# A change to a kernel

A Trainium2 kernel in Tile for eight cores. Each change is traced through the code before it is run; then its result is given, and at the end why.

## The inputs

From the reference program:

~~~python
D_MODEL = 1024
BATCH = 1
SEQ = 512
DEPTH = 1
CHUNK = 64
Q_BLOCK = 128
HEAD_DIM = 64
ROT_DIM = HEAD_DIM // 4
ROPE_THETA = 500000.0
RMS_EPS = 1e-6
A_HEADS = 4
A_QK_DIM = HEAD_DIM
A_V_DIM = 2 * HEAD_DIM
A_WIDTH = A_HEADS * A_V_DIM
B_HEADS = 8
B_QK_DIM = HEAD_DIM
B_LATENT = 128
B_OUT_DIM = HEAD_DIM
B_WIDTH = B_HEADS * B_OUT_DIM
IDX_HEADS = 8
IDX_DIM = 64
IDX_TOPK_MAX = 256
MIX_WIDTH = A_WIDTH + B_WIDTH
IN_SIZES = (A_HEADS * A_QK_DIM, A_HEADS * A_QK_DIM, A_HEADS * A_QK_DIM, A_HEADS * A_QK_DIM,
            A_HEADS * A_V_DIM,
            B_HEADS * B_QK_DIM, B_QK_DIM, B_LATENT, IDX_HEADS * IDX_DIM, IDX_DIM, IDX_HEADS)
N_IN = sum(IN_SIZES)
N_EXPERTS = 32
TOP_K = 4
D_FF = D_MODEL
SWIGLU_LIMIT = 7.0
SWIGLU_ALPHA = 1.702
EXPERT_BLOCK = 256
kernel_name = "hybrid_diffattn_dsa_moe_block"
_drawn_inputs = setup_float32
def setup_float32(seed: int = 0) -> dict:
    key = jax.random.key(0)
    ks = jax.random.split(key, 24)
    def nrm(k, shape, scale):
        return jax.random.normal(k, shape, jnp.float32) * scale
    D = D_MODEL
    return {
        "x": nrm(ks[0], (BATCH, SEQ, D), 1.0),
        "c": nrm(ks[1], (BATCH, D), 1.0),
        "norm1_g": 1.0 + nrm(ks[2], (DEPTH, D), 0.02),
        "norm2_g": 1.0 + nrm(ks[3], (DEPTH, D), 0.02),
        "w_ada": nrm(ks[4], (DEPTH, D, 6 * D), D ** -0.5),
        "b_ada": nrm(ks[5], (DEPTH, 6 * D), 0.02),
        "w_in": nrm(ks[6], (DEPTH, D, N_IN), D ** -0.5),
        "w_out": nrm(ks[7], (DEPTH, MIX_WIDTH, D), MIX_WIDTH ** -0.5),
        "a_q_norm_g": 1.0 + nrm(ks[8], (DEPTH, A_QK_DIM), 0.02),
        "a_k_norm_g": 1.0 + nrm(ks[9], (DEPTH, A_QK_DIM), 0.02),
        "a_lambda": nrm(ks[10], (DEPTH, 4, A_QK_DIM), 0.1),
        "a_sub_g": 1.0 + nrm(ks[11], (DEPTH, A_V_DIM), 0.02),
        "b_q_norm_g": 1.0 + nrm(ks[12], (DEPTH, B_QK_DIM), 0.02),
        "b_k_norm_g": 1.0 + nrm(ks[13], (DEPTH, B_QK_DIM), 0.02),
        "b_kv_norm_g": 1.0 + nrm(ks[14], (DEPTH, B_LATENT), 0.02),
        "b_w_uv": nrm(ks[15], (DEPTH, B_HEADS, B_LATENT, B_OUT_DIM), B_LATENT ** -0.5),
        "router_w": nrm(ks[16], (DEPTH, D, N_EXPERTS), D ** -0.5),
        "router_b": nrm(ks[17], (DEPTH, N_EXPERTS), 0.01),
        "w_gate": nrm(ks[18], (DEPTH, N_EXPERTS, D, D_FF), D ** -0.5),
        "b_gate": nrm(ks[19], (DEPTH, N_EXPERTS, D_FF), 0.01),
        "w_up": nrm(ks[20], (DEPTH, N_EXPERTS, D, D_FF), D ** -0.5),
        "b_up": nrm(ks[21], (DEPTH, N_EXPERTS, D_FF), 0.01),
        "w_down": nrm(ks[22], (DEPTH, N_EXPERTS, D_FF, D), D_FF ** -0.5),
        "b_down": nrm(ks[23], (DEPTH, N_EXPERTS, D), 0.01),
    }
def setup_float32(seed=0):
    import zlib
    import numpy as np
    out = dict(_drawn_inputs(seed))
    spreads = {}
    factors = {'a_q_norm_g': 5.706,
     'a_k_norm_g': 6.586,
     'b_q_norm_g': 8.0,
     'b_k_norm_g': 8.0,
     'b_kv_norm_g': 4.006,
     'router_b': 3.878,
     'b_gate': 28.45,
     'b_up': 35.23,
     'b_down': 31.874,
     'norm2_g': 2.901,
     'a_sub_g': 6.411}
    for name, (base, spread) in spreads.items():
        noise = np.random.default_rng([zlib.crc32(name.encode()), seed]).standard_normal(out[name].shape)
        drawn = base * np.exp(spread * noise) if base else spread * noise
        out[name] = __import__('jax').numpy.asarray(drawn.astype(out[name].dtype))
    for name, factor in factors.items():
        out[name] = (out[name] * factor).astype(out[name].dtype)
    return out
def setup_inputs():
    return {k: jnp.asarray(v).astype(jnp.bfloat16) for k, v in setup_float32(0).items()}
~~~

## The kernel

This version passes the check below. Parts that the changes do not touch are left out, as marked.

~~~python
import math
import numpy as np
import ml_dtypes
import concourse.bass as bass
import concourse.tile as tile
from concourse import mybir
BF = mybir.dt.bfloat16
F16 = mybir.dt.float16
F32 = mybir.dt.float32
I32 = mybir.dt.int32
AF = mybir.ActivationFunctionType
OP = mybir.AluOpType
AX = mybir.AxisListType
GROUPS = [list(range(8))]
EPS = 1e-6
NEG = -1.0e9
def input_shard_spec():
    s8 = ("core_a", "core_b", "hbm")
    return {
        "x": (None, s8, None),
        "w_ada": (None, None, s8),
        "b_ada": (None, s8),
# ... lines 23 to 32 left out
    pos = np.arange(512, dtype=np.float64)
# ... lines 34 to 75 left out
def kernel(tc, ins, outs):
# ... lines 77 to 85 left out
    V, S, T, P, Y = nc.vector, nc.scalar, nc.tensor, nc.gpsimd, nc.sync
    mm = T.matmul
    def bc(ap, n):
        return ap.unsqueeze(2).to_broadcast([ap.shape[0], ap.shape[1], n])
    def bm(ap, n):
        return ap.unsqueeze(1).to_broadcast([ap.shape[0], n, ap.shape[1]])
    def allgather(dst, src, pattern, stream=None):
        with tc.collective(replica_groups=GROUPS, shared_outs=[dst], sems=1, stream=stream) as cc:
            (r,) = cc.sems
            cc.remote_dma_broadcast_einops(dst, src, remote_sem=r, repeat=pattern)
            trig = cc.last_trigger
            cc.wait_inc(r, 16, acquire=[dst])
        return trig
    def alltoall(dst, src, pattern, stream=None):
        with tc.collective(replica_groups=GROUPS, shared_outs=[dst], sems=1, stream=stream) as cc:
            (r,) = cc.sems
            cc.remote_dma_broadcast_einops(dst, src, remote_sem=r, rearrange=pattern)
            cc.wait_inc(r, 16, acquire=[dst])
    ENG = mybir.EngineType
    SYNC = mybir.DependencyInfo(mybir.DependencyClass.Sync, mybir.DependencyReason.DATA)
    def after(load, other):
        tc.add_manual_dep(load.ins, other.ins.name, SYNC, reason="the send goes first")
    RING = 12
    with tc.sbuf_pool(name="cst", bufs=1) as cp, tc.sbuf_pool(name="ring", bufs=RING) as rp, \
            tc.psum_pool(name="ps", bufs=8) as pp, tc.sbuf_pool(name="late", bufs=1) as pl:
        def bank(dt=F32, n=512):
            return pp.tile([128, n], dt, name="bank", tag="bank")
        def view(ps, n):
            return ps[:, 0:64 * n].rearrange("p (c t) -> p c t", t=64)
        def unit():
            return rp.tile([128, 8, 512], BF, name="u", tag="u")
        pid = Y.partition_id()
        pc = cp.tile([128, 314], F32, name="pc")
        mrow = cp.tile([1, 512], BF, name="mrow")
        c16 = cp.tile([128, 256], F16, name="c16")
        cbf = cp.tile([128, 640], BF, name="cbf")
        id16, rot16 = c16[:, 0:128], c16[:, 128:256]
        idb, blkb, upb, repb = cbf[:, 0:128], cbf[:, 128:256], cbf[:, 256:384], (cbf[:, 384:512], cbf[:, 512:640])
        ctab, stab, mcol, sel, idf = pc[:, 0:64], pc[:, 64:128], pc[:, 128:132], pc[:, 132:136], pc[:, 136:264]
        anti, want = pc[0:49, 264:313], pc[0:1, 313:314]
        onesb = cp.tile([128, 128], BF, name="onesb")
        epst = cp.tile([128, 1], F32, name="epst")
        modall = cp.tile([128, 8, 6], F32, name="modall")
        ebias = cp.tile([128, 96], F32, name="ebias")
        x1T = cp.tile([128, 8, 64], F32, name="x1T")
        md = modall[:].rearrange("p r f -> p (r f)")
        hall = cp.tile([128, 8, 8, 64], BF, name="hall")
        gall = cp.tile([32, 8, 64], F32, name="gall")
        h2 = pl.tile([128, 8, 64], F32, name="h2")
        h2h = pl.tile([128, 8, 64], F16, name="h2h")
        h2l = pl.tile([128, 8, 64], F16, name="h2l")
        h2b = pl.tile([128, 8, 64], BF, name="h2b")
        lgs = pl.tile([64, 4, 32], F32, name="lgs")
        v8r = pl.tile([64, 8], F32, name="v8r")
        nm = pl.tile([64, 4], F32, name="nm")
        gown = pl.tile([32, 64], F32, name="gown")
        rows2 = pl.tile([96, 128], BF, name="rows2")
        rotf = cp.tile([128, 128], F32, name="rotf")
        rw = pl.tile([128, 8, 32], BF, name="rw")
        rb = pl.tile([1, 32], BF, name="rb")
        dum = pl.tile([128, 1], F32, name="dum")
        dall = pl.tile([128, 8, 1], F32, name="dall")
        def rsq(dst, src, inv_n, tmp):
            S.activation(tmp, src, AF.Ln, bias=epst[:src.shape[0], :], scale=inv_n)
            S.activation(dst, tmp, AF.Exp, scale=-0.5)
        units = {}
        wgv = ins["w_gate"][0].rearrange("e (k p) n -> e p k n", p=128)
        wuvv = ins["w_up"][0].rearrange("e (k p) n -> e p k n", p=128)
        wdv = ins["w_down"][0].rearrange("e (k p) n -> e p k n", p=128)
        order = []
        def ghalf(e, hf):
            order.append(("g", e, hf))
            order.append(("u", e, hf))
# ... lines 159 to 164 left out
        def load_unit(dep=None):
            kind, e, hf = key = order.pop(0)
            u = unit()
            src = {"g": wgv, "u": wuvv, "d": wdv}[kind]
            i = Y.dma_start(out=u[:], in_=src[e, :, :, 512 * hf:512 * hf + 512])
            if dep is not None:
                after(i, dep)
            units[key] = u
        wrk = {ENG.PE, ENG.Activation, ENG.DVE, ENG.SP}
        with tc.manual_schedule(engines=wrk), tc.sbuf_pool(name="pa", bufs=1) as pa, tc.sbuf_pool(name="pw", bufs=1) as pw:
            xt = pa.tile([64, 1024], BF, name="xt")
            rowc = pa.tile([8, 128], BF, name="rowc")
            rows1 = pa.tile([22, 128], BF, name="rows1")
            rows3 = pa.tile([6, 128], BF, name="rows3")
            wuv = pa.tile([128, 8, 64], BF, name="wuv")
            lamv = pa.tile([128, 256], BF, name="lamv")
            def rowsof(ap, n):
                return ap.rearrange("o (r q) -> (o r) q", q=n)
            S.preload_act_table_set("natural_log_exp_and_others")
# ... lines 184 to 186 left out
            zrow = pa.tile([1, 256], BF, name="zrow")
# ... lines 188 to 192 left out
            def adav(k):
                u = ada[0 if k < 4 else 1][:].rearrange("p a b -> p (a b)")
                return u[:, (k % 4) * 768:(k % 4) * 768 + 768]
            def ldada(g_):
                Y.dma_start(out=ada[g_][:].rearrange("p a b -> p (a b)")[:, 0:3072].rearrange("p (k n) -> p k n", n=768),
                            in_=wav[:, 4 * g_:4 * g_ + 4, :])
# ... lines 199 to 211 left out
            wv_ = ins["w_in"][0].rearrange("(k p) n -> p k n", p=128)
            def ld(dst, lo, hi, dep=None):
                i = Y.dma_start(out=dst, in_=wv_[:, :, lo:hi])
                if dep is not None:
                    after(i, dep)
# ... lines 217 to 219 left out
            Y.dma_start(out=mrow[:], in_=mrd[bass.ds(pid, 1), :])
            def warm(n, dep=None):
                ps = bank()
                for i in range(n):
                    w_ = mm(ps[:], lhsT=idb, rhs=cbf[:, 0:512], start=True, stop=True)
                    if dep is not None and i == 0:
                        after(w_, dep)
            tp = bank(BF)
            T.transpose(tp[:, 0:8], rowc[:], idb[0:8, 0:8])
            csl = pa.tile([128, 8], F32, name="csl")
            sl = pa.tile([128, 8], F32, name="sl")
            sl2 = pa.tile([128, 8], F32, name="sl2")
            shl = pa.tile([128, 8, 2], F16, name="shl")
# ... lines 233 to 242 left out
            xr = pa.tile([64, 1024], F32, name="xr")
            ssx = pa.tile([64, 1], F32, name="ssx")
            rx = pa.tile([64, 4], F32, name="rx")
# ... lines 246 to 259 left out
            cols = cp.tile([128, 28], F32, name="cols")
# ... lines 261 to 264 left out
            mown = pa.tile([128, 6], F32, name="mown")
# ... lines 266 to 282 left out
            gq = pa.tile([128, 4], F32, name="gq")
            V.tensor_scalar(gq[:], cols[:, 22:26], 0.125, None, OP.mult)
            gsub = pa.tile([128, 1], F32, name="gsub")
            V.tensor_scalar(gsub[:], cols[:, 26:27], 0.8, None, OP.mult)
            gkv = cols[:, 27:28]
            idf2 = pa.tile([128, 64], F32, name="idf2")
            V.tensor_tensor(idf2[:], repb[0][:, 0:64], repb[1][:, 0:64], OP.add)
            ikp = pa.tile([128, 2, 64], F16, name="ikp")
            qih = pa.tile([128, 4, 128], F16, name="qih")
            qil = pa.tile([128, 4, 128], F16, name="qil")
            qbd = pa.tile([128, 8, 128], F16, name="qbd")
            qbl = pa.tile([128, 8, 128], F16, name="qbl")
# ... lines 295 to 298 left out
            blkf = pa.tile([128, 128], F32, name="blkf")
            V.tensor_copy(blkf[:], blkb)
            onesf = pa.tile([128, 1], F32, name="onesf")
            V.memset(onesf[:], 1.0)
            ikall = pa.tile([128, 2, 8, 64], F16, name="ikall")
            kall = pa.tile([128, 10, 8, 64], F16, name="kall")
            vall = pa.tile([128, 5, 8, 64], F16, name="vall")
            kp = pa.tile([128, 10, 64], F16, name="kp")
            vp = pa.tile([128, 5, 64], F16, name="vp")
            g1c = pa.tile([128, 8], F32, name="g1c")
            V.scalar_tensor_tensor(g1c[:], md[:, 8:16], 1.0, n1g, OP.add, OP.mult)
            hT = [pa.tile([128, 4, 64], F32, name="hT%d" % i) for i in range(2)]
            hhi = [pa.tile([128, 4, 64], F16, name="hhi%d" % i) for i in range(2)]
            hlo = [pa.tile([128, 4, 64], F16, name="hlo%d" % i) for i in range(2)]
# ... lines 313 to 319 left out
            V.tensor_tensor(hlo[1][:], hT[1][:], hhi[1][:], OP.subtract)
            def proj(dst, w, col, m, hs):
                n = len(hs) * 8
                i = 0
                for h in hs:
                    for k in range(8):
                        mm(dst, lhsT=w[:, k, col:col + m], rhs=h[k // 4][:, k % 4, :], start=(i == 0), stop=(i == n - 1))
                        i += 1
            def ropemm(raw, nch):
                rp_ = bank()
                mm(rp_[:, 0:nch * 64], lhsT=rotf[:], rhs=raw, start=True, stop=True)
                return view(rp_, nch)
            def sbuf(ps, nch, eng=None):
                raw = pw.tile([128, nch, 64], F32, name="raw%d" % nch)
                S.copy(raw[:], view(ps, nch))
                return raw[:]
            def sumsq(ps, nch, ones, dt=F32):
                sq = pw.tile([128, 5 if dt == F32 else 8, 64], dt, name="sq%d" % (dt == F32), tag="sq%d" % (dt == F32))
                S.activation(sq[:, 0:nch], ps, AF.Square)
                ss = bank()
                mm(ss[:, 0:nch * 64], lhsT=ones, rhs=sq[:, 0:nch], start=True, stop=True)
                return view(ss, nch)
            def rstd(ssv, nch, inv_n):
                ln = pw.tile([128, 5, 64], F32, name="ln")
                rs = pw.tile([128, 5, 64], F32, name="rs")
                rsq(rs[:, 0:nch], ssv, inv_n, ln[:, 0:nch])
                return rs
# ... lines 347 to 352 left out
            i1 = pa.tile([128, 64], F32, name="i1")
            i2 = pa.tile([128, 64], F32, name="i2")
# ... lines 355 to 383 left out
            t1 = pw.tile([128, 5, 64], F32, name="t1")
            t2 = pw.tile([128, 5, 64], F32, name="t2")
# ... lines 386 to 392 left out
            wsel = pa.tile([128, 4], F32, name="wsel")
# ... lines 394 to 397 left out
            wdg = pa.tile([128, 4, 64], F32, name="wdg")
# ... lines 399 to 401 left out
            rels = {}
            def halves(ap, h):
                return ap.rearrange("p (r h t) -> p r h t", h=2, t=32)[:, :, h, :]
            def sc_qk(j):
                ps = bank()
                for i, (a, b) in enumerate(((qih, 0), (qih, 1), (qil, 0))):
                    mm(ps[:], lhsT=a[:, j, :], rhs=ikall[:, b], start=(i == 0), stop=(i == 2))
                rels[j] = pw.tile([128, 512], F32, name="rel%d" % j, tag="rel%d" % j)
                S.activation(rels[j][:], ps[:], AF.Relu)
            def sc_w(j):
                for h in range(2):
                    mm(sph[64 * h:64 * h + 64, :], lhsT=wdg[:, j, :], rhs=halves(rels[j][:], h), start=False, stop=(j == 3))
            mm(sph, lhsT=onesb[0:1, :], rhs=halves(mrow[:], 0), start=True, stop=False)
            sqk = pw.tile([128, 512], F32, name="sqk", tag="rel3")[:, 0:320].rearrange("p (c t) -> p c t", t=64)
# ... lines 416 to 424 left out
            kn = pw.tile([128, 5, 64], F32, name="kn")
# ... lines 426 to 432 left out
            t1 = pw.tile([128, 5, 64], F32, name="t1")
            t2 = pw.tile([128, 5, 64], F32, name="t2")
# ... lines 435 to 444 left out
            sc0 = pa.tile([128, 256], F32, name="sc0")
            S.copy(sc0[:], sph)
            ROUNDS = 11
            wka = pa.tile([128, 256], F32, name="wka")
            wkb = pa.tile([128, 256], F32, name="wkb")
            selb = pa.tile([128, 256], BF, name="selb")
            lst = pa.tile([128, 8 * ROUNDS], F32, name="lst")
            lts = pa.tile([49, 128], F32, name="lts")
            mgd = pa.tile([128, 49], F32, name="mgd")
            thr = pa.tile([128, 1], F32, name="thr")
            cnt = pa.tile([128, 1], F32, name="cnt")
            bad = pa.tile([1, 1], I32, name="bad")
            fulla, fullb = xr[:, 0:512], xr[:, 512:1024]
            def topk():
                cur = sph
                for r in range(ROUNDS):
                    v8 = lst[:, 8 * r:8 * r + 8]
                    yield V.max(v8, cur)
                    nxt = wka if r % 2 == 0 else wkb
                    if r < ROUNDS - 1:
                        yield V.match_replace(nxt[:], v8, cur, -3.0e38)
                    cur = nxt[:]
            def topk_end1():
                lt = bank()
                T.transpose(lt[0:49, 0:128], lst[:, 39:88], idf)
                V.tensor_copy(lts[:, 0:64], lt[0:49, 64:128])
                V.tensor_copy(lts[:, 64:128], lt[0:49, 0:64])
            def topk_end1b():
                rv = bank()
                mm(rv[:, 0:49], lhsT=lts[:], rhs=anti, start=True, stop=True)
                V.tensor_tensor(mgd[:], rv[:, 0:49], lst[:, 39:88], OP.min)
                V.tensor_reduce(thr[:], mgd[:], AX.X, OP.max)
                V.tensor_scalar(thr[:], thr[:], 0.5 * NEG, None, OP.max)
                V.tensor_scalar(wka[:], sc0[:], thr[:, 0:1], 0.0, OP.is_ge, OP.add, accum_out=cnt[:])
            def topk_end2():
                tot = bank()
                mm(tot[0:1, 0:1], lhsT=cnt[:], rhs=onesf[:], start=True, stop=True)
                V.tensor_scalar(selb[:], sc0[:], thr[:, 0:1], NEG, OP.is_lt, OP.mult)
                V.tensor_scalar(bad[:], tot[0:1, 0:1], want, None, OP.not_equal)
# ... lines 484 to 503 left out
            def step(n):
                for _ in range(n):
                    i = next(tk, None)
                    if i is not None:
                        last[0] = i
            def qproj(u, cs, ps):
                for c in cs:
                    proj(view(ps, 4)[:, c, :], u, 128 * c, 128, both)
            def qfin1(gi, psq, rs):
                kn = pw.tile([128, 512], F32, name="qkn%d" % (gi // 2), tag="rel%d" % (gi // 2))[:, 0:256].rearrange("p (c t) -> p c t", t=64)
                V.scalar_tensor_tensor(kn, psq, gq[:, gi:gi + 1], rs[:, 0:4], OP.mult, OP.mult)
                t1 = pw.tile([128, 512], F32, name="qt%d" % (gi // 2), tag="rel%d" % (2 + gi // 2))[:, 0:256].rearrange("p (c t) -> p c t", t=64)
                P.tensor_tensor(t1, kn, bm(ctab, 4), OP.mult)
                return t1, ropemm(kn, 4)
            def qfin2(half, t1, rpv):
                t2 = pw.tile([128, 4, 64], F32, name="qu%d" % half, tag="qu")
                V.tensor_tensor(t2[:], rpv, bm(stab, 4), OP.mult)
                P.tensor_tensor(t1, t1, t2[:], OP.add)
                for hf in range(2):
                    pr, cr = slice(64 * hf, 64 * hf + 64), slice(64 * hf, 64 * hf + 64)
                    S.copy(qbd[pr, 4 * half:4 * half + 4, cr], t1[pr])
                    P.tensor_tensor(qbl[pr, 4 * half:4 * half + 4, cr], t1[pr], qbd[pr, 4 * half:4 * half + 4, cr], OP.subtract)
# ... lines 526 to 552 left out
            lp = pa.tile([128, 2, 64], F32, name="lp")
            l2 = pa.tile([128, 2], F32, name="l2")
            neglam = pa.tile([128, 1], F32, name="neglam")
            lv = lamv[:].rearrange("p (a b d) -> p a b d", a=2, b=2)
            wuvs = pa.tile([128, 512], F16, name="wuvs")
# ... lines 558 to 564 left out
            vtok = pa.tile([128, 4, 512], F16, name="vtok")
            vb = pa.tile([128, 4, 512], F16, name="vb")
            g2c = pa.tile([128, 8], F32, name="g2c")
            P.tensor_scalar(g2c[:], md[:, 32:40], 1.0, None, OP.add)
            P.tensor_tensor(g2c[:], g2c[:], n2g, OP.mult)
            lgc = pa.tile([64, 32], F32, name="lgc")
            rc2 = pa.tile([64, 2], F32, name="rc2")
            shf = pa.tile([128, 8], F16, name="shf")
            shr = pa.tile([128, 8], F32, name="shr")
            shb = pa.tile([128, 2, 8, 64], F16, name="shb")
# ... lines 575 to 578 left out
            mx = pa.tile([128, 8], F32, name="mx")
            sm = pa.tile([128, 8], F32, name="sm")
            rc = pa.tile([128, 8], F32, name="rc")
            dg = pa.tile([128, 8, 128], F16, name="dg")
            pj = {}
            def vtokens(kb):
                tp = bank(F16, 512)
                for c in range(4):
                    T.transpose(tp[:, 128 * c:128 * c + 128], vall[:, c, 2 * kb:2 * kb + 2, :], id16)
                S.copy(vtok[:, kb, :], tp[:, 0:512])
            def vlat(kb):
                ps = bank()
                mm(ps[:], lhsT=vall[:, 4, 2 * kb:2 * kb + 2, :], rhs=wuvs[:], start=True, stop=True)
                S.copy(vb[:, kb, :], ps[:])
            def scores(j):
                ps = bank()
                kc = min(j, 4)
                mm(ps[:], lhsT=qbd[:, j, :], rhs=kall[:, kc], start=True, stop=False)
                mm(ps[:], lhsT=qbd[:, j, :], rhs=kall[:, 5 + kc], start=False, stop=False)
                if j < 4:
                    mm(ps[:], lhsT=onesb[0:1, :], rhs=mrow[:], start=False, stop=False)
                mm(ps[:], lhsT=qbl[:, j, :], rhs=kall[:, kc], start=False, stop=(j < 4))
                return ps
            def rowmax(j, ps):
                V.tensor_reduce(mx[:, j:j + 1], ps[:], AX.X, OP.max, negate=True)
            def expo(j, ps):
                p = pw.tile([128, 512], F16, name="p%d" % (j % 4))
                S.activation(p[:], ps[:], AF.Exp, bias=mx[:, j:j + 1], accum_out=sm[:, j:j + 1])
                pj[j] = p
            def diag(j):
                V.reciprocal(rc[:, j:j + 1], sm[:, j:j + 1])
                if 2 <= j < 4:
                    V.tensor_scalar(dg[:, j, :], id16, rc[:, j:j + 1], neglam[:, 0:1], OP.mult, OP.mult)
                else:
                    V.tensor_scalar(dg[:, j, :], id16, rc[:, j:j + 1], None, OP.mult)
            def transmm(js):
                ps = bank()
                for kb in range(4):
                    for i, j in enumerate(js):
                        mm(ps[:, 128 * kb:128 * kb + 128], lhsT=pj[j][:, 128 * kb:128 * kb + 128], rhs=dg[:, j, :],
                           start=(i == 0), stop=(i == len(js) - 1))
                return ps
            def transev(ps, nm_, eng):
                pt = pw.tile([128, 4, 128], F16, name=nm_, tag=nm_)
                dst = pt[:].rearrange("p a b -> p (a b)")
                if eng is S:
                    S.copy(dst, ps[:])
                else:
                    V.tensor_copy(dst, ps[:])
                return pt
            abA = pa.tile([128, 4, 64], F16, name="abA")
            abB = [pa.tile([128, 2, 64], F16, name="abB%d" % i) for i in range(2)]
# ... lines 631 to 668 left out
            for half in range(2):
                mm(mps[half][:, 0:256], lhsT=onesb[0:1, :], rhs=zrow[:], start=True, stop=False)
            def outp(src, ks, sp):
                for half in range(2):
                    for dch in range(4):
                        for i, k in enumerate(ks):
                            mm(view(mps[half], 4)[:, dch, :], lhsT=uo[half][:, k, 128 * dch:128 * dch + 128], rhs=src[:, i, :],
                               start=False, stop=(sp and k == ks[-1] and dch == 3))
# ... lines 677 to 710 left out
            sq = pw.tile([128, 8, 64], BF, name="sqx", tag="sq0")
            ss = bank()
            sc = bank()
            xg = [pw.tile([128, 512], F32, name="xg%d" % i, tag="rel%d" % i)[:, 0:256].rearrange("p (c t) -> p c t", t=64) for i in range(2)]
            mx1 = pw.tile([128, 512], F32, name="mx1", tag="rel2")[:, 0:256].rearrange("p (c t) -> p c t", t=64)
# ... lines 716 to 728 left out
            r2 = pa.tile([128, 2, 64], F32, name="r2")
# ... lines 730 to 763 left out
        with tc.manual_schedule(engines=moe), tc.sbuf_pool(name="pm", bufs=1) as pm:
            while order:
                load_unit(tr_g)
            iot = pm.tile([128, 256], BF, name="iot")
            P.iota(iot[:], pattern=[[1, 256]], base=1, channel_multiplier=0, allow_small_or_imprecise_dtypes=True)
            xe = [pm.tile([128, 8, 256], BF, name="xe%d" % i) for i in range(2)]
            gt = [pm.tile([128, 8, 256], BF, name="gt%d" % i) for i in range(2)]
            ut = pm.tile([128, 8, 256], BF, name="ut")
            th = pm.tile([128, 8, 256], BF, name="th")
            ty = [pm.tile([128, 8, 256], BF, name="ty%d" % i) for i in range(2)]
            y = [pm.tile([128, 2, 1024], BF, name="y%d" % i) for i in range(3)]
            pt = [pm.tile([128, 2, 512], BF, name="ptm%d" % i) for i in range(4)]
            pe = [pm.tile([128, 4, 256], BF, name="pe%d" % i) for i in range(4)]
            pg = pm.tile([128, 4, 256], BF, name="peg")
            p01 = pm.tile([128, 8, 512], BF, name="p01")
# ... lines 779 to 786 left out
            h2t = [pm.tile([128, 4, 512], BF, name="h2t%d" % i) for i in range(2)]
            go = pm.tile([128, 4, 4], F32, name="go")
            mk = pm.tile([128, 4, 4], BF, name="mk")
            cni = pm.tile([1, 4], I32, name="cni")
            pos = pm.tile([128, 4, 4], F32, name="pos")
            gp, cps, pps = bank(), bank(), bank()
            gpv = gp[:, 0:16].rearrange("p (b e) -> p b e", e=4)
            def h2tok(b):
                tpb = bank(BF, 1024)
                for dch in range(8):
                    T.transpose(tpb[:, 128 * dch:128 * dch + 128], hall[:, dch, 2 * b:2 * b + 2, :], idb)
                S.copy(h2t[0][:, b, :], tpb[:, 0:512])
                V.tensor_copy(h2t[1][:, b, :], tpb[:, 512:1024])
# ... lines 800 to 812 left out
            cnt_ = {}
            def load_counts(nm_, eng, kind):
                cnt_[nm_] = nc.values_load_multi_w_load_instructions(cni[0:1, 0:4], engines=[kind], min_val=1, max_val=256)[1]
            def regs(nm_, eng, e, shapes):
                srs = [eng.shape_register(8 * i + e) for i in range(len(shapes))]
                eng.move_shape(srs, [f(cnt_[nm_][e]) for f in shapes])
                for i, r in enumerate(srs):
                    nreg[nm_, 4 * i + e] = r
            def sh_n(n):
                return [(1, n)]
            def sh_half(n):
                return [(1, n), (256, 4)]
            def sh_512(n):
                return [(1, ((n - 1) >> 7) * 511 + 1)]
            def sh_128(n):
                return [(1, ((n - 1) >> 7) * 127 + 1)]
            def regs_t(e):
                regs("t", T, e, (sh_n, sh_512, sh_128))
            def regs_s(e):
                regs("s", S, e, (sh_n, sh_512))
            def regs_v(e):
                regs("v", V, e, (sh_n, sh_half))
            def onehot(e):
                for b in range(4):
                    V.tensor_scalar(pe[e][:, b, :], iot[:], pos[:, b, e:e + 1], None, OP.is_equal)
            onehot(0)
            h2tok(2)
            h2tok(3)
# ... lines 841 to 847 left out
            tp = bank(BF)
            T.transpose(tp[:, 0:96], rows2[:], idb[0:96, 0:96])
            V.tensor_copy(ebias[:], tp[:, 0:96])
            def dyn(ap, nm_, i):
                return ap.shape_from_register(nreg[nm_, i])
            def gather(e):
                x_ = xe[e % 2]
                for dch in range(8):
                    ps = bank()
                    for b in range(4):
                        mm(dyn(ps[:, 0:256], "t", e), lhsT=h2t[dch // 4][:, b, 128 * (dch % 4):128 * (dch % 4) + 128],
                           rhs=dyn(pe[e][:, b, :], "t", e), start=(b == 0), stop=(b == 3))
                    if dch % 2 == 0:
                        S.activation(dyn(x_[:, dch, :], "s", e), dyn(ps[:, 0:256], "s", e), AF.Copy)
                    else:
                        V.tensor_copy(dyn(x_[:, dch, :], "v", e), dyn(ps[:, 0:256], "v", e))
            def scatter_onehot(e):
                for b in range(4):
                    V.tensor_scalar(pg[:, b, :], iot[:], pos[:, b, e:e + 1], go[:, b, e:e + 1], OP.is_equal, OP.mult)
            def scatter_t(e):
                tpp = bank(BF, 1024)
                for b in range(4):
                    T.transpose(tpp[:, 128 * b:128 * b + 128], pg[:, b, 0:128], idb)
                S.copy(pt[e][:, 0, :], tpp[:, 0:512])
                ps = bank()
                for b in range(4):
                    mm(dyn(ps[:, 128 * b:128 * b + 128], "t", 8 + e), lhsT=pg[:, b, 128:256], rhs=dyn(idb, "t", 8 + e), start=True, stop=True)
                S.activation(dyn(pt[e][:, 1, :], "s", 4 + e), dyn(ps[:], "s", 4 + e), AF.Copy)
            def gateup(e, hf):
                x_, a = xe[e % 2], gt[e % 2]
                for f in range(4 * hf, 4 * hf + 4):
                    fo = (f % 4) * 128
                    pg_, pu_ = bank(), bank()
                    for dst, kind in ((pg_, "g"), (pu_, "u")):
                        w = units[kind, e, hf]
                        for k in range(8):
                            mm(dyn(dst[:, 0:256], "t", e), lhsT=w[:, k, fo:fo + 128], rhs=dyn(x_[:, k, :], "t", e), start=(k == 0), stop=(k == 7))
                    gd, ud = dyn(a[:, f, :], "v", e), dyn(ut[:, f, :], "v", e)
                    V.tensor_scalar(gd, dyn(pg_[:, 0:256], "v", e), ebias[:, 8 * e + f:8 * e + f + 1], 7.0, OP.add, OP.min)
                    V.tensor_scalar(ud, dyn(pu_[:, 0:256], "v", e), ebias[:, 32 + 8 * e + f:33 + 8 * e + f], 7.0, OP.add, OP.min)
                    S.activation(dyn(th[:, f, :], "s", e), dyn(a[:, f, :], "s", e), AF.Tanh, scale=0.851)
                ff = slice(4 * hf, 4 * hf + 4)
                uh = dyn(ut[:, ff, :], "v", 4 + e)
                V.tensor_scalar(uh, uh, -7.0, 1.0, OP.max, OP.add)
                c0, c1 = slice(0, 128), slice(128, 256)
                V.tensor_tensor(ut[:, ff, c0], ut[:, ff, c0], a[:, ff, c0], OP.mult)
                V.scalar_tensor_tensor(a[:, ff, c0], th[:, ff, c0], 1.0, ut[:, ff, c0], OP.add, OP.mult)
                P.tensor_tensor(ut[:, ff, c1], ut[:, ff, c1], a[:, ff, c1], OP.mult)
                P.tensor_tensor(th[:, ff, c1], th[:, ff, c1], ut[:, ff, c1], OP.mult)
                P.tensor_tensor(a[:, ff, c1], th[:, ff, c1], ut[:, ff, c1], OP.add)
            def down(e):
                a, t_ = gt[e % 2], ty[e % 2]
                for dch in range(8):
                    w = units["d", e, dch // 4]
                    do = (dch % 4) * 128
                    ps = bank()
                    for f in range(8):
                        mm(dyn(ps[:, 0:256], "t", e), lhsT=w[:, f, do:do + 128], rhs=dyn(a[:, f, :], "t", e), start=(f == 0), stop=(f == 7))
                    bia = ebias[:, 64 + 8 * e + dch:65 + 8 * e + dch]
                    if dch % 2 == 0:
                        V.tensor_scalar(dyn(t_[:, dch, :], "v", e), dyn(ps[:, 0:256], "v", e), 0.5, bia, OP.mult, OP.add)
                    else:
                        S.activation(dyn(t_[:, dch, :], "s", e), dyn(ps[:, 0:256], "s", e), AF.Identity, scale=0.5, bias=bia)
            def totok(e):
                t_ = ty[e % 2]
                tpy = bank(BF, 1024)
                for dch in range(8):
                    T.transpose(tpy[:, 128 * dch:128 * dch + 128], t_[:, dch, 0:128], idb)
                S.copy(y[e % 3][:, 0, 0:512], tpy[:, 0:512])
                V.tensor_copy(y[e % 3][:, 0, 512:1024], tpy[:, 512:1024])
                for q in range(2):
                    ps = bank()
                    for i in range(4):
                        mm(dyn(ps[:, 128 * i:128 * i + 128], "t", 8 + e), lhsT=t_[:, 4 * q + i, 128:256], rhs=dyn(idb, "t", 8 + e), start=True, stop=True)
                    S.activation(dyn(y[e % 3][:, 1, 512 * q:512 * q + 512], "s", 4 + e), dyn(ps[:], "s", 4 + e), AF.Copy)
            def combine(es, dch, extra=None):
                ps = bank()
                n = len(es)
                for i, e in enumerate(es):
                    mm(ps[:], lhsT=y[e % 3][:, 0, 128 * dch:128 * dch + 128], rhs=pt[e][:, 0, :], start=(i == 0), stop=False)
                if extra is not None:
                    mm(ps[:], lhsT=idb, rhs=extra, start=False, stop=False)
                for i, e in enumerate(es):
                    mm(dyn(ps[:], "t", 4 + e), lhsT=y[e % 3][:, 1, 128 * dch:128 * dch + 128], rhs=dyn(pt[e][:, 1, :], "t", 4 + e), start=False, stop=(i == n - 1))
                return ps
            gather(0)
            for t_ in (gt[0], ut):
                V.memset(t_[:, :, 0:128], 0.0)
# ... lines 936 to 939 left out
            for e in range(4):
                gateup(e, 0)
                if e < 3:
                    onehot(e + 1)
# ... lines 944 to 952 left out
            for dch in range(8):
                ps = combine((0, 1, 2), dch)
                if dch % 2 == 0:
                    S.copy(p01[:, dch, :], ps[:])
                else:
                    V.tensor_scalar(p01[:, dch, :], ps[:], md[:, 40 + dch:41 + dch], None, OP.mult)
            down(3)
            totok(3)
            oo = pm.tile([64, 1024], BF, name="oo")
            ov = out[0].rearrange("(r t) f -> t r f", t=64)
            part_, rsv_ = unit(), unit()
            part, rsv = ([u[:].rearrange("p a b -> p (a b)").rearrange("p (h s k t) -> p h s k t", h=2, s=8, k=4)[:, i] for i in range(2)]
                         for u in (part_, rsv_))
            for hf in range(2):
                for d_ in range(4):
                    dch = 4 * hf + d_
                    dst = part[hf][:, :, d_, :]
                    gcol = md[:, 40 + dch:41 + dch]
                    if d_ % 2 == 0:
                        ps = combine((3,), dch, p01[:, dch, :])
                        S.activation(dst, ps[:].rearrange("p (s t) -> p s t", t=64), AF.Copy, scale=gcol)
                    else:
                        ps = combine((3,), dch)
                        V.scalar_tensor_tensor(dst, ps[:].rearrange("p (s t) -> p s t", t=64), gcol,
                                               p01[:, dch, :].rearrange("p (s t) -> p s t", t=64), OP.mult, OP.add)
                alltoall(rsv[hf], part[hf], "R p S k t -> S p R k t", (None, "second")[hf])
            warm(6)
            fin = [bank(), bank()]
            oav, trs = [], []
            for hf in range(2):
                for k in range(4):
                    mm(fin[hf][0:64, 128 * k:128 * k + 128], lhsT=x1T[:, 4 * hf + k, :], rhs=idf, start=(k == 0), stop=False)
            for hf in range(2):
                for k in range(4):
                    for r in range(8):
                        mm(fin[hf][0:64, 128 * k:128 * k + 128], lhsT=rsv[hf][:, r, k, :], rhs=idb, start=False, stop=(k == 3 and r == 7))
                if hf == 0:
                    S.copy(oo[:, 0:512], fin[0][0:64, :])
                else:
                    V.tensor_copy(oo[:, 512:1024], fin[1][0:64, :])
                oall = unit()
                oav.append(oall[0:64].rearrange("p a b -> p (a b)").rearrange("p (r f) -> p r f", r=8))
                trs.append(allgather(oav[hf], oo[:, 512 * hf:512 * hf + 512], "R p f -> S p R f", (None, "second")[hf]))
            after(Y.dma_start(out=ov[:, :, 0:512], in_=oav[0]), trs[1])
            Y.dma_start(out=ov[:, :, 512:1024], in_=oav[1])
~~~

## The check

Each version is built for the chip and then run in the instruction-level simulator with its race detector on. The run must end, and the outputs must be finite and agree with the reference within bounds. A version can fail by a data race, a semaphore race, a deadlock, NaN or inf, wrong values, a read of memory that it has not written, or a refusal by the build. The simulator fills memory that was never written with NaN and refuses most reads of bytes that still belong to an earlier tile. Tile gives a tile its slot at its first write; tiles of one tag take their slots in the order in which the code first writes them, while other ready work may be reordered; a deadlock over slots is found when the kernel is built.

## Change 1, to the kernel above

~~~diff
--- before.py
+++ after.py
@@ -787,7 +787,10 @@
             h2t = [pm.tile([128, 4, 512], BF, name="h2t%d" % i) for i in range(2)]
             go = pm.tile([128, 4, 4], F32, name="go")
             mk = pm.tile([128, 4, 4], BF, name="mk")
-            cni = pm.tile([1, 4], I32, name="cni")
+            cni = pm.tile([1, 5], I32, name="cni")
+            cnm = pm.tile([1, 1], F32, name="cnm")
+            posx = pm.tile([128, 4, 4], F32, name="posx")
+            over = []
             pos = pm.tile([128, 4, 4], F32, name="pos")
             gp, cps, pps = bank(), bank(), bank()
             gpv = gp[:, 0:16].rearrange("p (b e) -> p b e", e=4)
@@ -834,7 +837,7 @@
                 regs("v", V, e, (sh_n, sh_half))
             def onehot(e):
                 for b in range(4):
-                    V.tensor_scalar(pe[e][:, b, :], iot[:], pos[:, b, e:e + 1], None, OP.is_equal)
+                    V.tensor_scalar((pe[0] if over else pe[e])[:, b, :], iot[:], (posx if over else pos)[:, b, e:e + 1], None, OP.is_equal)
             onehot(0)
             h2tok(2)
             h2tok(3)
@@ -849,32 +852,39 @@
             T.transpose(tp[:, 0:96], rows2[:], idb[0:96, 0:96])
             V.tensor_copy(ebias[:], tp[:, 0:96])
             def dyn(ap, nm_, i):
-                return ap.shape_from_register(nreg[nm_, i])
+                return ap if over else ap.shape_from_register(nreg[nm_, i])
+            def par(bufs, e):
+                return bufs[0] if over else bufs[e % 2]
+            def ybuf(e):
+                return y[1] if over else y[e % 3]
+            def place():
+                return posx if over else pos
             def gather(e):
-                x_ = xe[e % 2]
+                x_, pe_ = par(xe, e), pe[0] if over else pe[e]
                 for dch in range(8):
                     ps = bank()
                     for b in range(4):
                         mm(dyn(ps[:, 0:256], "t", e), lhsT=h2t[dch // 4][:, b, 128 * (dch % 4):128 * (dch % 4) + 128],
-                           rhs=dyn(pe[e][:, b, :], "t", e), start=(b == 0), stop=(b == 3))
+                           rhs=dyn(pe_[:, b, :], "t", e), start=(b == 0), stop=(b == 3))
                     if dch % 2 == 0:
                         S.activation(dyn(x_[:, dch, :], "s", e), dyn(ps[:, 0:256], "s", e), AF.Copy)
                     else:
                         V.tensor_copy(dyn(x_[:, dch, :], "v", e), dyn(ps[:, 0:256], "v", e))
             def scatter_onehot(e):
                 for b in range(4):
-                    V.tensor_scalar(pg[:, b, :], iot[:], pos[:, b, e:e + 1], go[:, b, e:e + 1], OP.is_equal, OP.mult)
+                    V.tensor_scalar(pg[:, b, :], iot[:], place()[:, b, e:e + 1], go[:, b, e:e + 1], OP.is_equal, OP.mult)
             def scatter_t(e):
+                pt_ = pt[0] if over else pt[e]
                 tpp = bank(BF, 1024)
                 for b in range(4):
                     T.transpose(tpp[:, 128 * b:128 * b + 128], pg[:, b, 0:128], idb)
-                S.copy(pt[e][:, 0, :], tpp[:, 0:512])
+                S.copy(pt_[:, 0, :], tpp[:, 0:512])
                 ps = bank()
                 for b in range(4):
                     mm(dyn(ps[:, 128 * b:128 * b + 128], "t", 8 + e), lhsT=pg[:, b, 128:256], rhs=dyn(idb, "t", 8 + e), start=True, stop=True)
-                S.activation(dyn(pt[e][:, 1, :], "s", 4 + e), dyn(ps[:], "s", 4 + e), AF.Copy)
+                S.activation(dyn(pt_[:, 1, :], "s", 4 + e), dyn(ps[:], "s", 4 + e), AF.Copy)
             def gateup(e, hf):
-                x_, a = xe[e % 2], gt[e % 2]
+                x_, a = par(xe, e), par(gt, e)
                 for f in range(4 * hf, 4 * hf + 4):
                     fo = (f % 4) * 128
                     pg_, pu_ = bank(), bank()
@@ -892,12 +902,13 @@
                 c0, c1 = slice(0, 128), slice(128, 256)
                 V.tensor_tensor(ut[:, ff, c0], ut[:, ff, c0], a[:, ff, c0], OP.mult)
                 V.scalar_tensor_tensor(a[:, ff, c0], th[:, ff, c0], 1.0, ut[:, ff, c0], OP.add, OP.mult)
-                P.tensor_tensor(ut[:, ff, c1], ut[:, ff, c1], a[:, ff, c1], OP.mult)
-                P.tensor_tensor(th[:, ff, c1], th[:, ff, c1], ut[:, ff, c1], OP.mult)
-                P.tensor_tensor(a[:, ff, c1], th[:, ff, c1], ut[:, ff, c1], OP.add)
-            def down(e):
-                a, t_ = gt[e % 2], ty[e % 2]
-                for dch in range(8):
+                G_ = V if over else P
+                G_.tensor_tensor(ut[:, ff, c1], ut[:, ff, c1], a[:, ff, c1], OP.mult)
+                G_.tensor_tensor(th[:, ff, c1], th[:, ff, c1], ut[:, ff, c1], OP.mult)
+                G_.tensor_tensor(a[:, ff, c1], th[:, ff, c1], ut[:, ff, c1], OP.add)
+            def down(e, chunks=range(8)):
+                a, t_ = par(gt, e), par(ty, e)
+                for dch in chunks:
                     w = units["d", e, dch // 4]
                     do = (dch % 4) * 128
                     ps = bank()
@@ -908,27 +919,30 @@
                         V.tensor_scalar(dyn(t_[:, dch, :], "v", e), dyn(ps[:, 0:256], "v", e), 0.5, bia, OP.mult, OP.add)
                     else:
                         S.activation(dyn(t_[:, dch, :], "s", e), dyn(ps[:, 0:256], "s", e), AF.Identity, scale=0.5, bias=bia)
-            def totok(e):
-                t_ = ty[e % 2]
-                tpy = bank(BF, 1024)
-                for dch in range(8):
-                    T.transpose(tpy[:, 128 * dch:128 * dch + 128], t_[:, dch, 0:128], idb)
-                S.copy(y[e % 3][:, 0, 0:512], tpy[:, 0:512])
-                V.tensor_copy(y[e % 3][:, 0, 512:1024], tpy[:, 512:1024])
-                for q in range(2):
+            def totok(e, hvs=(0, 1)):
+                t_, y_ = par(ty, e), ybuf(e)
+                for q in hvs:
+                    tpy = bank(BF)
+                    for i in range(4):
+                        T.transpose(tpy[:, 128 * i:128 * i + 128], t_[:, 4 * q + i, 0:128], idb)
+                    if q == 0:
+                        S.copy(y_[:, 0, 0:512], tpy[:, 0:512])
+                    else:
+                        V.tensor_copy(y_[:, 0, 512:1024], tpy[:, 0:512])
+                for q in hvs:
                     ps = bank()
                     for i in range(4):
                         mm(dyn(ps[:, 128 * i:128 * i + 128], "t", 8 + e), lhsT=t_[:, 4 * q + i, 128:256], rhs=dyn(idb, "t", 8 + e), start=True, stop=True)
-                    S.activation(dyn(y[e % 3][:, 1, 512 * q:512 * q + 512], "s", 4 + e), dyn(ps[:], "s", 4 + e), AF.Copy)
+                    S.activation(dyn(y_[:, 1, 512 * q:512 * q + 512], "s", 4 + e), dyn(ps[:], "s", 4 + e), AF.Copy)
             def combine(es, dch, extra=None):
                 ps = bank()
                 n = len(es)
                 for i, e in enumerate(es):
-                    mm(ps[:], lhsT=y[e % 3][:, 0, 128 * dch:128 * dch + 128], rhs=pt[e][:, 0, :], start=(i == 0), stop=False)
+                    mm(ps[:], lhsT=ybuf(e)[:, 0, 128 * dch:128 * dch + 128], rhs=(pt[0] if over else pt[e])[:, 0, :], start=(i == 0), stop=False)
                 if extra is not None:
                     mm(ps[:], lhsT=idb, rhs=extra, start=False, stop=False)
                 for i, e in enumerate(es):
-                    mm(dyn(ps[:], "t", 4 + e), lhsT=y[e % 3][:, 1, 128 * dch:128 * dch + 128], rhs=dyn(pt[e][:, 1, :], "t", 4 + e), start=False, stop=(i == n - 1))
+                    mm(dyn(ps[:], "t", 4 + e), lhsT=ybuf(e)[:, 1, 128 * dch:128 * dch + 128], rhs=dyn((pt[0] if over else pt[e])[:, 1, :], "t", 4 + e), start=False, stop=(i == n - 1))
                 return ps
             gather(0)
             for t_ in (gt[0], ut):
@@ -937,6 +951,9 @@
                 regs_t(e)
                 regs_s(e)
                 regs_v(e)
+            V.tensor_reduce(cnm[:], cps[0:1, 0:4], AX.X, OP.max)
+            V.tensor_scalar(cni[:, 4:5], cnm[:], 256.5, None, OP.is_gt)
+            more = nc.values_load(cni[0:1, 4:5], engines=[ENG.PE, ENG.Activation, ENG.DVE, ENG.SP], min_val=0, max_val=1)
             for e in range(4):
                 gateup(e, 0)
                 if e < 3:
@@ -956,17 +973,42 @@
                     S.copy(p01[:, dch, :], ps[:])
                 else:
                     V.tensor_scalar(p01[:, dch, :], ps[:], md[:, 40 + dch:41 + dch], None, OP.mult)
-            down(3)
-            totok(3)
-            oo = pm.tile([64, 1024], BF, name="oo")
-            ov = out[0].rearrange("(r t) f -> t r f", t=64)
+            again = {key: unit() for key in (("g", 0), ("g", 1), ("u", 0), ("u", 1), ("d", 0), ("d", 1))}
+            with tc.If(more > 0):
+                over.append(True)
+                first = dict(units)
+                V.tensor_scalar(posx[:], pos[:], -256.0, None, OP.add)
+                for e in range(4):
+                    for (kind, hf), u in again.items():
+                        src = {"g": wgv, "u": wuvv, "d": wdv}[kind]
+                        Y.dma_start(out=u[:], in_=src[e, :, :, 512 * hf:512 * hf + 512])
+                        units[kind, e, hf] = u
+                    onehot(e)
+                    scatter_onehot(e)
+                    gather(e)
+                    scatter_t(e)
+                    gateup(e, 0)
+                    gateup(e, 1)
+                    down(e)
+                    totok(e)
+                    for dch in range(8):
+                        ps = combine((e,), dch)
+                        V.scalar_tensor_tensor(p01[:, dch, :], ps[:], md[:, 40 + dch:41 + dch] if dch % 2 else 1.0, p01[:, dch, :], OP.mult, OP.add)
+                over.clear()
+                units.update(first)
+            oo = pm.tile([128, 2, 256], BF, name="oo")
+            x1p = pm.tile([128, 8, 64], F32, name="x1p")
+            for hf in range(2):
+                for kk in range(2):
+                    P.tensor_copy(x1p[:, 4 * hf + 2 * kk:4 * hf + 2 * kk + 2], x1T[:, 4 * hf + kk:4 * hf + 4:2])
+            ov = out[0].rearrange("(r t) (h q c) -> h q t r c", t=64, h=2, q=2)
             part_, rsv_ = unit(), unit()
             part, rsv = ([u[:].rearrange("p a b -> p (a b)").rearrange("p (h s k t) -> p h s k t", h=2, s=8, k=4)[:, i] for i in range(2)]
                          for u in (part_, rsv_))
-            for hf in range(2):
+            def send(hf):
                 for d_ in range(4):
                     dch = 4 * hf + d_
-                    dst = part[hf][:, :, d_, :]
+                    dst = part[hf][:, :, (0, 2, 1, 3)[d_], :]
                     gcol = md[:, 40 + dch:41 + dch]
                     if d_ % 2 == 0:
                         ps = combine((3,), dch, p01[:, dch, :])
@@ -976,22 +1018,26 @@
                         V.scalar_tensor_tensor(dst, ps[:].rearrange("p (s t) -> p s t", t=64), gcol,
                                                p01[:, dch, :].rearrange("p (s t) -> p s t", t=64), OP.mult, OP.add)
                 alltoall(rsv[hf], part[hf], "R p S k t -> S p R k t", (None, "second")[hf])
-            warm(6)
+            down(3, range(6))
+            totok(3, (0,))
+            down(3, range(6, 8))
+            send(0)
+            totok(3, (1,))
+            send(1)
             fin = [bank(), bank()]
-            oav, trs = [], []
             for hf in range(2):
-                for k in range(4):
-                    mm(fin[hf][0:64, 128 * k:128 * k + 128], lhsT=x1T[:, 4 * hf + k, :], rhs=idf, start=(k == 0), stop=False)
+                for kk in range(2):
+                    mm(fin[hf][:, 128 * kk:128 * kk + 128], lhsT=x1p[:, 4 * hf + 2 * kk:4 * hf + 2 * kk + 2, :], rhs=idf, start=(kk == 0), stop=False)
             for hf in range(2):
-                for k in range(4):
+                for kk in range(2):
                     for r in range(8):
-                        mm(fin[hf][0:64, 128 * k:128 * k + 128], lhsT=rsv[hf][:, r, k, :], rhs=idb, start=False, stop=(k == 3 and r == 7))
+                        mm(fin[hf][:, 128 * kk:128 * kk + 128], lhsT=rsv[hf][:, r, 2 * kk:2 * kk + 2, :], rhs=idb, start=False, stop=(kk == 1 and r == 7))
                 if hf == 0:
-                    S.copy(oo[:, 0:512], fin[0][0:64, :])
+                    S.copy(oo[:, 0], fin[0][:, 0:256])
                 else:
-                    V.tensor_copy(oo[:, 512:1024], fin[1][0:64, :])
+                    V.tensor_copy(oo[:, 1], fin[1][:, 0:256])
                 oall = unit()
-                oav.append(oall[0:64].rearrange("p a b -> p (a b)").rearrange("p (r f) -> p r f", r=8))
-                trs.append(allgather(oav[hf], oo[:, 512 * hf:512 * hf + 512], "R p f -> S p R f", (None, "second")[hf]))
-            after(Y.dma_start(out=ov[:, :, 0:512], in_=oav[0]), trs[1])
-            Y.dma_start(out=ov[:, :, 512:1024], in_=oav[1])
+                oav = oall[:].rearrange("p a b -> p (a b)")[:, 0:2048].rearrange("p (r c) -> p r c", r=8)
+                allgather(oav, oo[:, hf], "R p c -> S p R c", (None, "second")[hf])
+                for q in range(2):
+                    Y.dma_start(out=ov[hf, q], in_=oav[64 * q:64 * q + 64])
~~~

### Trace

1. Hunks, in order.
 - Tiles: `cni` grows to [1, 5]; new `cnm` [1,1], `posx` [128,4,4], and a Python list `over`.
 - `onehot`: picks `pe[0]`/`posx` when `over` is non-empty.
 - `dyn` returns the plain view under `over`; `par`, `ybuf`, `place` select buffers; `gather`, `scatter_*`, `gateup` use them.
 - `gateup` tail: VectorE replaces GpSimd under `over`. `down` takes a chunk range; `totok` takes halves and one half-bank transpose tile per half.
 - `combine` uses `ybuf` and `pt[0]` under `over`.
 - After `gather(0)`: late read of `cps`, flag in `cni[:, 4:5]`, `values_load` on four engines.
 - `again`: six ring units, an `If` body for tokens above 256, then `oo` [128,2,256], `x1p`, new `ov` view.
 - Tail: `send(hf)` interleaved with `down`/`totok`; 128-partition `fin`; output in four DMAs; `warm(6)` and one `after` go.

2. `V.tensor_reduce(cnm[:], cps[0:1, 0:4], AX.X, OP.max)`. Is `cps` still its own bank here? Between its allocation and this read come h2tok(2), h2tok(3), `tp` and eight gather banks, more than eight in all. A release depends on all accessors, so the slot is simply held longer, and the others come from a free pool. If slots rotated strictly, `mps`, which stays live across many `bank()` calls, could not work. One extra held bank leaves at least five during `gather(0)`, which needs one at a time. No cycle follows.

3. What `cps[0:1, 0:4]` holds is written in lines 800 to 812, left out, as is the write of `cni`. `load_counts` reads `cni[0:1, 0:4]`, consistent with four counts. Whether the hidden write says `cni[:]` against a four-wide source, which five columns would break, cannot be read from the printed lines.

4. The flag: `V.tensor_scalar(cni[:, 4:5], cnm[:], 256.5, None, OP.is_gt)` gives 0 or 1 in I32, as `bad` does. `cnm` is written by the instruction before; Tile supplies the wait that the Trainium skill demands for a same-engine read after write. SP meets its `values_load` after all `load_unit` calls, which precede it in program order; those wait for compute and, through `after`, for sends, and neither needs anything from SP afterwards. No deadlock.

5. Is the `If` body safe if taken? `posx = pos - 256`; `iot` runs 1 to 256, so position 257 gives 1 and 512 gives 256. First trip e=0: loads go to the six `again` units; `pe[0]`, `xe[0]`, `gt[0]`, `ty[0]`, `y[1]`, `pt[0]` are written full width: where `dyn` is used, it returns the plain view. Last trip e=3: the same buffers again, with reuse ordered by Tile.

6. What must survive the body for `down(3)`: `gt[1]`, `units["d",3,*]` (restored by `units.update(first)`), `ty[1]`, `y[3 % 3]` = `y[0]`, `pt[3]`. None of `gt[0]`, `ty[0]`, `y[1]`, `pt[0]` is among them. `y[1]` and `pt[0]` were last read by `combine((0, 1, 2), dch)`, earlier. The calls that use `pg` for expert 3 lie in 944 to 952, left out; anything there precedes the body. Nothing live is overwritten in the printed lines.

7. Scaling in the body: even `dch` adds with 1.0, odd with `md` column 40+dch. The p01 loop scaled only odd chunks, and `send` scales even ones afterwards (`d_ % 2` equals `dch % 2`). The two agree. With 512 tokens, four of 32 experts each, 64 per expert is the mean, so the body is probably skipped. Pool has no instruction inside it (`G_ = V`), matching the four engines of `values_load`.

8. Ring slots, 12. At the body the two d units of expert 3 are still live, and six for `again` make eight. Afterwards two d units, `part_`, `rsv_` and two `oall` make six. The dict order g0, g1, u0, u1, d0, d1 is also the write order. Slots suffice.

9. Space. Constants 17,820 B, late 6,804, ring 12 × 8192 = 98,304, new pm on printed tiles 83,704: total 206,632 of about 212,992 (208 KiB). Growth is 1,096 B: `x1p` 2048, `posx` 64, `cnm` 4, `cni` 4, less 1024 for `oo`. About 6 KiB remains before padding and anything in 779 to 786.

10. Interleaving. `down(3, range(6))` writes `ty[1]` chunks 0–5; `totok(3, (0,))` reads 0–3 and writes `y[0]` columns 0:512 in both token halves. `send(0)` reads chunks 0–3, the same columns. `down` 6–7, then `totok(3, (1,))` reads 4–7 and writes 512:1024, which `send(1)` reads. Each read follows its write. `bank(BF)` holds 512 columns, and four transposes fill it.

11. Permutation. `dst` slot (0,2,1,3)[d_]: chunks 0,2 in slots 0,1, and chunks 1,3 in slots 2,3. For kk=0, `rsv[hf][:, r, 0:2, :]` is chunks 0,2; for kk=1, chunks 1,3. `x1p` from `x1T[:, 4*hf+kk:4*hf+4:2]` for hf=1, kk=1 takes chunks 5,7 into slots 6,7, and the matmul reads 6:8. Thus `fin[hf][64q+t, 128kk+p]` is chunk 4hf+2q+kk, and `(h q c)` with c = 128kk+p gives 512h+256q+128kk+p. It matches.

12. Accumulation in `fin`: only kk=0 has start. The Trainium skill's PSUM page says that this clears the whole 2 KiB bank over the quadrants written, here all four since M=128. kk=1 then finds clear bits and overwrites, and the bf16 matmuls add. Columns 0:256 are all written before the copies to `oo`.

13. Gather and output: `oav` is [128, 8, 256], `oo[:, hf]` is [128, 256], pattern `R p c -> S p R c`. `ov[hf, q]` is t,r,c = [64, 8, 256], as is `oav[64*q:64*q+64]`. The four DMAs cover the 512 × 1024 output.

14. Was the removed `after(..., trs[1])` a needed wait? It only put a send ahead of a store. The store still waits through `acquire=[dst]` on its own gather, and no core's first gather needs another's second. `warm(6)` produced nothing that is read. The copies of `x1p` by GpSimd touch SBUF only and precede the f32 matmuls as tracked dependencies.

15. Weighing: no certain fault on the printed lines. Residual risk is the hidden `cni`/`cps` lines and how the builder treats an `If` under a manual schedule with tiles first written inside. The riskiest new access is the late `cps` read, closed by the release that waits for all accessors. The version is expected to pass.

Verdict before the run: it passes the check (chance of passing: 77 in 100).

### Result

The version passed the check.

## Why change 1 passed

A near version read memory that it had not written, or went out of bounds:

~~~text
concourse.bass_interp.WorkerFailure: Worker process crashed during simulation: 1 (exit code 1), 2 (exit code 1), 3 (exit code 1), 4 (exit code 1), 5 (exit code 1), 6 (exit code 1), 7 (exit code 1), 8 (exit code 1)
Worker 1 raised RuntimeError: Attempt to read data for sbuf tensor u_3255 (id: 221) accessed memory that's potentially conflicting with
- u_1469 (line 116, id: 177)
(The other workers' errors are in this exception's `raised`, and on stderr.)
~~~

From that version to this one:

~~~diff
--- before.py
+++ after.py
@@ -977,4 +977,5 @@
             with tc.If(more > 0):
                 over.append(True)
+                first = dict(units)
                 V.tensor_scalar(posx[:], pos[:], -256.0, None, OP.add)
                 for e in range(4):
@@ -995,4 +996,5 @@
                         V.scalar_tensor_tensor(p01[:, dch, :], ps[:], md[:, 40 + dch:41 + dch] if dch % 2 else 1.0, p01[:, dch, :], OP.mult, OP.add)
                 over.clear()
+                units.update(first)
             oo = pm.tile([128, 2, 256], BF, name="oo")
             x1p = pm.tile([128, 8, 64], F32, name="x1p")
~~~

The likeliest place to break is the Python dictionary `units` across the overflow body. Inside `tc.If(more > 0)` the line `units[kind, e, hf] = u` replaces every key with one of the six `again` tiles, and these six are reloaded for e = 0 to 3. After the body `down(3, range(6))` still reads `units["d", e, dch // 4]`, meaning the expert 3 tiles loaded by `load_unit`. `first = dict(units)` taken before the loop and `units.update(first)` after it give those names back.

The near version lacks exactly these two lines. There `down(3)` would name the `again` tiles, whose only writes stand in the arm; the message, a read of `u_3255` in bytes conflicting with the earlier `u_1469`, fits an arm that was skipped. The message does not name the reading instruction. But the two lines change only what `units` names after the arm, and there `down(3)` alone reads `units`, under its d keys; so `u_3255` is best read as one of the two d tiles of `again`. The deciding rule, that the simulator refuses most reads of bytes that still belong to an earlier tile, this one among them, comes from the check and the message.

The other data crossing the join is safe in the printed code: `y[1]`, `pt[0]`, `gt[0]` and `ty[0]` are not what expert 3 reads later, and `p01` was filled before the `If`. The arm's arithmetic is shown by no run if, as is likely, no count passed 256.

On a chip. No chip run of this version is shown, and a pass in the simulator leaves that open.

The trace in hindsight. The forecast was right. Step 6 decided it: it names `units["d",3,*]` as needed after the body and `units.update(first)` as what restores it, which is one of the near version's two missing lines. Recounted: 17,820 + 6,804 + 98,304 + 83,704 = 206,632 bytes, and growth 2048 + 64 + 4 + 4 - 1024 = 1,096. Steps 3, 6 and 9 rested partly on left-out lines (the writes of `cni` and `cps`, lines 944 to 952, lines 779 to 786). Step 7's "probably skipped" was a guess from the mean of 64. The pass settles the doubts over `cni` growing to five columns, over space, and over an `If` in a manual schedule being built; it does not exercise the arm if it was skipped.

To carry over. When a conditional arm is traced once in Python and rebinds names in a dictionary to tiles written only in that arm, check that every name read after the arm is put back to the tile written on both paths.
